# A change to a kernel

A Trainium2 kernel in Tile. Each change is traced through the code before it is run; then its result is given, and at the end why.

## The inputs

From the reference program:

~~~python
D_MODEL = 1024
BATCH = 1
SEQ = 512
DEPTH = 2
CTX_LEN = 256
GRID_W = 64
N_MOD = 6
RMS_EPS = 1e-6
NEG_INF = -1e30
D_POOL = D_MODEL // 2
POOL_WINDOWS = (2, 4, 8, 16)
D_POOL_GROUP = D_POOL // len(POOL_WINDOWS)
NA_HEAD_DIM = 64
D_NA = D_MODEL - D_POOL
NA_HEADS = D_NA // NA_HEAD_DIM
WIN_R = 8
WIN_C = 16
D_IN_EVEN = D_POOL + 3 * D_NA
RW_HEAD = 64
RW_HEADS = D_MODEL // RW_HEAD
DECAY_LORA = 64
AAA_LORA = 64
GATE_LORA = 128
GN_EPS = 64e-5
D_FF = 4 * D_MODEL
DEPTH_2 = 1
MLA_HEADS = 8
MLA_NOPE = 64
MLA_ROPE = 32
MLA_V = 64
MLA_Q_LORA = 512
MLA_KV_LORA = 256
DIL_HEADS = 8
DIL_HEAD_DIM = 64
DIL_PATTERNS = ((128, 1), (512, 4), (2048, 16))
DIL_WIDTH = DIL_HEADS * DIL_HEAD_DIM
MIX_WIDTH = MLA_HEADS * MLA_V + DIL_WIDTH
IN_COLS = MLA_Q_LORA + MLA_KV_LORA + MLA_ROPE + 3 * DIL_WIDTH
D_FF_2 = 2816
CONV_WIDTH = 3
ROPE_THETA = 10000.0
EPS = 1e-6
Q_BLOCK = 128
NEG_INF_2 = -1e30
_drawn_inputs = setup_inputs
def setup_inputs(seed=0):
    out = dict(first_inputs(seed))
    for name, value in second_inputs(seed + 1).items():
        if name != "x":
            out[name + "_2"] = value
    return out
def setup_inputs(seed=0):
    import zlib
    import numpy as np
    out = dict(_drawn_inputs(seed))
    spreads = {}
    factors = {'ev_rpb': 8.0,
     'rw_w1': 8.0,
     'rw_w2': 8.0,
     'rw_a0': 4.463,
     'rw_a1': 5.624,
     'rw_a2': 5.61,
     'rw_kk': 3.672,
     'rw_lnb': 8.0,
     'b_ada_2': 3.474,
     'g_mix_norm_2': 8.0,
     'g_q_lat_2': 8.0,
     'g_kv_lat_2': 8.0,
     'g_mla_q_nope_2': 8.0,
     'g_mla_q_pe_2': 8.0,
     'g_mla_k_nope_2': 8.0,
     'g_mla_k_pe_2': 8.0,
     'g_dil_q_2': 8.0,
     'g_dil_k_2': 8.0,
     'g_ffn_norm_2': 4.488,
     'b_conv_2': 8.0}
    for name, (base, spread) in spreads.items():
        noise = np.random.default_rng([zlib.crc32(name.encode()), seed]).standard_normal(out[name].shape)
        drawn = base * np.exp(spread * noise) if base else spread * noise
        out[name] = jnp.asarray(drawn.astype(out[name].dtype))
    for name, factor in factors.items():
        out[name] = (out[name] * factor).astype(out[name].dtype)
    return out
~~~

## The kernel

This version passes the check below. Parts that the changes do not touch are left out, as marked.

~~~python
import itertools
import math
from contextlib import ExitStack
import numpy as np
import concourse.bass as bass
import concourse.tile as tile
from concourse import mybir
F32 = mybir.dt.float32
F32R = mybir.dt.float32r
BF16 = mybir.dt.bfloat16
I32 = mybir.dt.int32
AF = mybir.ActivationFunctionType
# ... lines 13 to 16 left out
NX, NC_, D = 512, 256, 1024
NT = NX + NC_
# ... lines 19 to 48 left out
def _consts():
# ... lines 50 to 80 left out
    blk = np.concatenate([strict, incl], 1)
# ... lines 82 to 218 left out
class Scan:
    def __init__(self, prog):
# ... lines 221 to 224 left out
        self.fp = self.pool("sc_f", 1, "right")
        self.hp, self.lp = {True: self.pool("sc_h0", 1, "right")}, {True: self.pool("sc_l0", 1, "right")}
        self.sp = self.pool("sc_s", 1, "right")
        self.mscan, self.mdiag = self.const("mscan"), self.const("mdiag")
        self.mreset = self.cp.tile([128, NT], BF16, name="mreset")
        nc.vector.memset(self.mreset, 1.0)
        nc.vector.memset(self.mreset[:, ::CH], 0.0)
        self.P = self.cp.tile([128, 2, NT // CH, 1 + CH], F32, name="P")
# ... lines 233 to 235 left out
        self.al = self.cp.tile([128, 2, 16], F32, name="al")
        self.be = self.cp.tile([128, 2, 16], F32, name="be")
        ka = prog.col("ka", 0, 16)
        for slot in range(2):
            rb, rk = (slice(0, 64), slice(64, 128)) if slot == 0 else (slice(64, 128), slice(0, 64))
            nc.vector.memset(self.al[rb, slot, :], -0.5)
            nc.vector.memset(self.be[rb, slot, :], -0.5)
            nc.vector.tensor_scalar(self.al[rk, slot, :], ka[rk], 0.5, None, ALU.mult)
            nc.vector.tensor_scalar(self.be[rk, slot, :], ka[rk], -0.5, 1.0, ALU.mult, ALU.add)
    def pool(self, name, bufs, side="left"):
        self.pools.append(self.p.tc.alloc_tile_pool(name=name, bufs=bufs, side=side))
        return self.pools[-1]
    def const(self, name):
        o, n = CST[name]
        t = self.cp.tile([128, n], F32, name="c_" + name)
        self.nc.gpsimd.dma_start(t, self.p.i["cst"][:, o:o + n])
        return t
    def late(self):
# ... lines 254 to 256 left out
        self.tmp, self.zp = self.pool("tmp", 3), self.pool("sc_z", 2)
        self.hp[False], self.lp[False] = self.pool("sc_h1", 1), self.pool("sc_l1", 1)
# ... lines 259 to 264 left out
    def front(self, blk):
        nc = self.nc
        C0 = math.exp(-0.5)
        NP = NT // CH
        ident = self.p.cst("ident")
        rows = slice(blk * 128, (blk + 1) * 128)
        fp, P, al, be = self.fp, self.P, self.al, self.be
# ... lines 272 to 279 stand in the diff
        def products(g, hd, Gs, bk):
            p0, na, G = g * 4, 4 if g else 2, Gs[g]
            nc_ = 8 // na
            mask = self.mscan.rearrange("p (a t) -> p a t", a=2)
            for c0 in range(0, 4, nc_):
                cs = slice(c0, c0 + nc_)
# ... lines 286 to 288 left out
                for d in range(2):
                    o = dr[1 - d]
                    nc.vector.tensor_tensor(G[o, d, cs], ps[o, :, d, :], mask[o, 0:1].to_broadcast([64, nc_, CH]), ALU.mult)
                    a, us = d * 64, slice(hd * NP + p0 + c0, hd * NP + p0 + c0 + nc_)
                    nc.scalar.copy(Ld[a:a + 32, us, :], ps[a:a + 32, :, d, :])
                    nc.scalar.copy(Ld[a + 32:a + 64, us, 0:32], ps[a + 32:a + 64, :, d, 32:64])
                if g:
                    nc.vector.tensor_tensor(G[:, 6:8, cs].rearrange("p d c t -> p c d t"), ps[:, :, 2:4, :],
                                            mask[:, 1:2].unsqueeze(1).to_broadcast([128, nc_, 2, CH]), ALU.mult)
# ... lines 298 to 303 left out
        for hd in range(2):
            h = blk * 2 + hd
            def load(name, n, src):
                t = fp.tile([128, n], F32, name=name, tag=name)
                nc.sync.dma_start(t, src[h])
                return t
            base0, base1, rd = load("base0", NT, self.p.b0), load("base1", NT, self.p.b1), load("rdup", NX, self.p.rd)
            s, ta = load("sg", NT, self.p.sd), load("ta", NT, self.p.td)
# ... lines 312 to 324 stand in the diff
            for g in range(3):
                t = fp.tile([128, 4, 2, CH], F32, name="bk", tag="bk", bufs=4)
                gs = slice(g * 4, g * 4 + 4)
                nc.vector.tensor_tensor(t[:, :, 0, :], v3(f0)[:, gs], v3(cs)[:, gs], ALU.mult)
                nc.vector.tensor_tensor(t[:, :, 1, :], v3(ta)[:, gs], v3(cs)[:, gs], ALU.mult)
                bk.append(t)
            Gs = []
            for g in range(3):
                early = blk % 3 == 0
                G = self.hp[early].tile([128, 8 if g else 4, 4, CH], F32, name="G", tag=f"G{g > 0}", bufs=(4 if early else 8) if g else (2 if early else 4))
                gs = slice(g * 256, (g + 1) * 256)
                for d, kk in enumerate((base0, base1)):
                    nc.vector.tensor_tensor(G[:, d], v3(kk[:, gs]), P[:, d, g * 4:(g + 1) * 4, :CH], ALU.mult)
                if g:
                    r = v3(rd[:, (g - 1) * 256:g * 256]).unsqueeze(1).to_broadcast([128, 2, 4, CH])
                    nc.vector.tensor_tensor(G[:, 2:4], r, P[:, :, g * 4:(g + 1) * 4, 1:], ALU.mult)
                Gs.append(G)
            pr = fp.tile([128, NX], F32, name="prod", tag="cs")
            nc.vector.tensor_tensor(pr[0:64, :], rd[0:64, :], ta[0:64, NC_:], ALU.mult)
# ... lines 344 to 350 stand in the diff
                if g < 3:
                    products(g, hd, Gs, bk)
                if g:
                    turn(g - 1, Gs, bk)
        nc.sync.dma_start(self.p.bd[rows, :], vb)
        self.now = blk, heads, Ld, PC
    def rest(self):
        nc = self.nc
        NP = NT // CH
        blk, heads, Ld, PC = self.now
        rows = slice(blk * 128, (blk + 1) * 128)
# ... lines 362 to 365 left out
        tmp = sp.tile([128, 32 * 32], F32, name="Mt", tag="Mt")
        nc.gpsimd.tensor_tensor(Ld[:, :24, :32], Ld[:, :24, :32], self.mdiag.unsqueeze(1).to_broadcast([128, 24, 32]), ALU.mult)
        nc.vector.transpose(M, Ld[:, :, :32].rearrange("p u t -> p t u"))
        for s in range(1, 31):
            a = M[:, s + 1:, s:s + 1].to_broadcast([128, 31 - s, s])
            b = M[:, s:s + 1, :s].to_broadcast([128, 31 - s, s])
            t = tmp[:, :(31 - s) * s].rearrange("p (a b) -> p a b", b=s)
            nc.gpsimd.tensor_tensor(t, a, b, ALU.mult)
            nc.gpsimd.tensor_tensor(M[:, s + 1:, :s], M[:, s + 1:, :s], t, ALU.add)
# ... lines 375 to 383 left out
        for hd in range(2):
            fps = self.p.pt("f")
            for p in range(NP):
                for d in range(2):
                    a, b = d * 64, d * 64 + 32
                    nc.tensor.matmul(fps[b:b + 32, p * 32:(p + 1) * 32], Ld[a:a + 32, hd * NP + p, 32:64], Dd[a:a + 32, hd * NP + p, :],
                                     start=True, stop=True)
            Fs = Ld[:, hd * NP:(hd + 1) * NP, 32:64]
# ... lines 392 to 395 left out
            for p in range(NP):
                for d in range(2):
                    a, b = d * 64, d * 64 + 32
                    nc.tensor.matmul(tps[b:b + 32, p * 32:(p + 1) * 32], Tt[b:b + 32, hd * NP + p, :], Fs[b:b + 32, p, :],
                                     start=True, stop=True)
            for d in range(2):
                b = d * 64 + 32
                nc.scalar.copy(T[b:b + 32, hd * NP:(hd + 1) * NP, 0:32], tps[b:b + 32, :NP * 32].rearrange("p (c k) -> p c k", k=32))
        def fold(g):
            n = 2 if g else 1
            for hd in range(2):
                G = heads[hd][g]
                pp = self.p.pt("f").rearrange("p (c a k) -> p c a k", c=4, a=2)
                for c in range(4):
                    for d in range(2):
                        nc.tensor.matmul(pp[dr[d], c, :n, :], T[dr[d], hd * NP + g * 4 + c, :],
                                         G[dr[d], 4 + d:8:2, c, :] if g else G[dr[d], 2 + d, c, :].unsqueeze(1), start=True, stop=True)
                for d in range(2):
                    o = G[dr[d], 4 + d:8:2] if g else G[dr[d], 2 + d].unsqueeze(1)
                    nc.scalar.copy(o.rearrange("p a c k -> p c a k"), pp[dr[d], :, :n, :])
        Y = self.p.pt("y")
        ZU = [None] * (NP + 1)
        def new_zu(p):
            t = self.zp.tile([128, 2, 2, 2, 64], F32, name="ZU", tag=f"ZU{blk % 2}")
            if p < NP:
                for d in range(2):
                    r = slice(64, 128) if d == 0 else slice(0, 64)
                    src = self.p.vt[d, p * CH:(p + 1) * CH, rows]
                    nc.sync.dma_start(t[r, d].rearrange("p z h k -> p z (h k)"), src.unsqueeze(1).to_broadcast([64, 2, 128]))
# ... lines 425 to 430 left out
        for p in range(NP):
# ... lines 432 to 434 left out
            ps = self.p.pt(f"b{blk % 2}")
            h3 = lambda o: ps[:, o:o + 128].rearrange("p (h k) -> p h k", h=2)
            x3, z3 = h3(0), h3(128)
            for hd in range(2):
                for d in range(2):
                    nc.tensor.matmul(x3[dr[d], hd, :], heads[hd][g][:, d, c, :], zu[:, d, 0, hd, :], start=True, stop=True)
            nc.scalar.copy(zu[dr[0], 0, 1], x3[dr[0]])
            nc.vector.tensor_copy(zu[dr[1], 1, 1], x3[dr[1]])
            if p + 1 < NP:
                for hd in range(2):
                    for d in range(2):
                        nc.tensor.matmul(z3[dr[d], hd, :], self.p.cst("ident")[:, dr[d]], zu[:, d, 0, hd, :], start=True, stop=False)
                        nc.tensor.matmul(z3[dr[d], hd, :], heads[hd][g][:, (4 if g else 2) + d, c, :], zu[:, d, 1, hd, :], start=False, stop=True)
                for d in range(2):
                    nc.vector.tensor_tensor(ZU[p + 1][dr[d], d, 0], z3[dr[d]], PC[dr[d], :, p].unsqueeze(2).to_broadcast([64, 2, 64]), ALU.mult)
            if p >= 4:
                yc = slice((p - 4) * 64, (p - 3) * 64), slice((NP - 1 - p) * 64, (NP - p) * 64)
                for d in range(2):
                    for hd in range(2):
                        tk = slice(None, None, 1 - 2 * d)
                        for i in range(2):
                            nc.tensor.matmul(Y[dr[hd], yc[d]], zu[:, d, i, hd, :], heads[hd][g][:, 2 + 4 * i + d, c, tk],
                                             start=p == 4 and d + i == 0, stop=p == NP - 1 and d + i == 2)
        y = self.tmp.tile([128, NX], F32, name="ysb", tag="t")
        nc.scalar.copy(y, Y)
        if blk == 0:
            self.p.tap("ysum0", y)
        sq = self.tmp.tile([128, 512], F32, name="sq", tag="t")
        nc.scalar.activation(sq, y, AF.Square)
        for tt in range(4):
            nc.tensor.matmul(Y[:, tt * 2:tt * 2 + 2], sq[:, tt * 128:(tt + 1) * 128], self.p.cst("sel64"), start=True, stop=True)
        v = self.p.small.tile([128, 8], F32, name="gnv", tag="gnv")
        nc.vector.tensor_scalar(v, Y[:, :8], 64e-5, None, ALU.add)
        r = self.p.rsqrt_small(v, 8, sqrt=False)
        g = self.tmp.tile([128, NX], F32, name="rb", tag="t")
        bc = self.p.bcast(r, NX, Y, ng=2, rb=g.rearrange("p (t k) -> p t k", k=128))
        vb = sq
        nc.sync.dma_start(vb, self.p.vd[rows, :])
        nc.sync.dma_start(g, self.p.bd[rows, :])
# ... lines 474 to 481 stand in the diff
        self.tc, self.nc, self.i, self.out, self.dbg = tc, tc.nc, ins, out, dbg
        self.stages = stages
        self.side = None
    def tap(self, name, ap):
        if self.dbg is not None and name in self.dbg:
            self.nc.sync.dma_start(self.dbg[name], ap)
    def col(self, name, j=0, n=1):
        o, k = COLS[name]
        return self.cols[:, o + j:o + j + n]
    def cst(self, name):
        o, n = CST[name]
        return self.cstt[:, o:o + n]
    def pt(self, tag, shape=(128, 512)):
        return self.psp[tag].tile(list(shape), F32, name=tag, tag=tag)
    def wload(self, src, n, queue=None):
        raw = self.wrp.tile([128, 2048], F32, name="wr", tag="wr")
# ... lines 498 to 515 left out
    def rsqrt_small(self, v, n, g="", sqrt=True):
# ... lines 517 to 520 left out
        if sqrt:
            nc.scalar.activation(t, v, AF.Sqrt)
            nc.vector.reciprocal(r, t)
        else:
            nc.vector.tensor_scalar(i, v.bitcast(I32), -0.5, float(0x5F3759DF), ALU.mult, ALU.add)
        for _ in range(1 if sqrt else 3):
            nc.vector.scalar_tensor_tensor(t, r, -0.5, r, ALU.mult, ALU.mult)
            nc.vector.tensor_tensor(t, t, v, ALU.mult)
            nc.vector.scalar_tensor_tensor(r, t, 1.5, r, ALU.add, ALU.mult)
        return r
    def bcast(self, r, n, bc=None, ng=1, rb=None):
        nc = self.nc
        nt = n // 128
        rb = rb or self.tmp.tile([128, 4, 128], F32, name="rb", tag="t")
        nc.vector.tensor_copy(rb[:, :nt, :].rearrange("p t (g k) -> p t g k", g=ng),
                              r.rearrange("p (t g) -> p t g", g=ng).unsqueeze(3).to_broadcast([128, nt, ng, 128 // ng]))
        bc = self.pt("st") if bc is None else bc
        for tt in range(nt):
            nc.tensor.matmul(bc[:, tt * 128:(tt + 1) * 128], rb[:, tt, :], self.cst("ident"), start=True, stop=True)
        return bc
    def norms(self):
        self.bp = self.tc.alloc_tile_pool(name=self.uniq("bp"), bufs=3, side="right")
    def uniq(self, name):
        self.nuniq = getattr(self, "nuniq", 0) + 1
        return f"{name}{self.nuniq}"
    def gt(self, g, tag="t", bufs=None):
        return self.bp.tile([128, 256], F32, name=tag, tag=f"{tag}{g}", bufs=bufs)
    def rms_bc(self, blocks, g, eps=1e-6):
        nc = self.nc
        ps = self.pt(f"s{g}")
        acc = self.gt(g, "acc", 1)
        for i, b in enumerate(blocks):
            sq = acc if i == 0 else self.gt(g)
            nc.scalar.activation(sq, b, AF.Square)
            if i:
                nc.gpsimd.tensor_tensor(acc, acc, sq, ALU.add)
        for tt in range(2):
            nc.tensor.transpose(ps[:, 256 + tt * 128:384 + tt * 128], acc[:, tt * 128:(tt + 1) * 128], self.cst("ident"))
        v = self.small.tile([128, 2], F32, name="rms_v", tag=f"rms_v{g}")
        nc.vector.tensor_reduce(v, ps[:, 256:].rearrange("p (t k) -> p t k", t=2), AX.X, ALU.add)
        nc.vector.tensor_scalar(v, v, 1.0 / (128 * len(blocks)), eps, ALU.mult, ALU.add)
        r = self.rsqrt_small(v, 2, g)
        return self.bcast(r, 256, ps, rb=self.gt(g).rearrange("p (t k) -> p t k", t=2))
    def modulate(self, blocks, g, bc, acol, scol, hi, lo, f32=None):
        nc = self.nc
        for i, b in enumerate(blocks):
            t = self.gt(g)
            nc.vector.scalar_tensor_tensor(t, b, acol(i), bc[:, :256], ALU.mult, ALU.mult)
            if f32 is not None:
                nc.scalar.activation(f32(i), t, AF.Identity, bias=scol(i))
                continue
            if scol is None:
                self.split_sb(hi[:, i, :], lo[:, i, :], t)
                continue
            nc.scalar.activation(hi[:, i, :], t, AF.Identity, bias=scol(i))
            nc.vector.scalar_tensor_tensor(lo[:, i, :], t, scol(i), hi[:, i, :], ALU.add, ALU.subtract)
    def residual(self, xs, ys, g, bc, gcol):
        nc = self.nc
        for i, (x, y) in enumerate(zip(xs, ys)):
            t = self.gt(g)
            nc.vector.scalar_tensor_tensor(t, y, gcol(i), bc[:, :256], ALU.mult, ALU.mult)
            nc.vector.tensor_tensor(x, x, t, ALU.add)
    def ada_vec(self, wname, bname, vecs, cgs, mod):
        nc = self.nc
        nv = vecs.shape[2]
        last = None
        for cg in cgs:
            acc = [self.adap.tile([128, 256], F32, name=f"acc{v}", tag=f"acc{v}", bufs=self.ada_bufs) for v in range(nv)]
            for kq in range(4):
                raw = self.adap.tile([128, 2, 256], F32, name="adaw", tag="adaw", bufs=2)
# ... lines 591 to 603 left out
    def ada_step(self, acc, w, s, first, dve):
        nc = self.nc
        if dve:
            if first:
                nc.vector.tensor_scalar(acc, w, s, None, ALU.mult)
            else:
                nc.vector.scalar_tensor_tensor(acc, w, s, acc, ALU.mult, ALU.add)
        elif first:
            nc.scalar.activation(acc, w, AF.Copy, scale=s)
        else:
            t = self.adap.tile([128, 256], F32, name="adat", tag="adat", bufs=3)
            nc.scalar.activation(t, w, AF.Copy, scale=s)
            nc.gpsimd.tensor_tensor(acc, acc, t, ALU.add)
# ... lines 617 to 619 left out
    def ada_sum(self, cg, acc, bname, mod):
        nc = self.nc
        nv = len(acc)
        ps = self.pt(self.adatag)
        for v in range(nv):
            for m in range(2):
                nc.tensor.transpose(ps[:, (m * nv + v) * 128:(m * nv + v + 1) * 128], acc[v][:, m * 128:(m + 1) * 128], self.cst("ident"))
        t = self.small.tile([128, 4], F32, name="ada_t", tag="ada_t")
        nc.vector.tensor_reduce(t[:, :2 * nv], ps[:, :256 * nv].rearrange("p (a b) -> p a b", b=128), AX.X, ALU.add)
        self.ada_bias(t, cg, nv, bname, mod)
    def ada_bias(self, ps, cg, nv, bname, mod):
        self.nc.vector.tensor_tensor(
            mod[:, cg * 2:(cg + 1) * 2, :], ps[:, :2 * nv].rearrange("p (a b) -> p a b", b=nv),
            self.col(bname, cg * 2, 2).unsqueeze(2).to_broadcast([128, 2, nv]), ALU.add)
# ... lines 634 to 643 left out
    def ada_first(self, act, mod):
# ... lines 645 to 650 left out
        for cg in range(8):
            if cg == 3:
                self.load_x()
            raws.append(room[cg] if cg < 6 else self.wrp.tile([128, 2048], F32, name="wr", tag="wr"))
# ... lines 655 to 675 left out
    def run(self):
        tc, nc = self.tc, self.nc
        with ExitStack() as ctx:
            E = ctx.enter_context
# ... lines 680 to 688 left out
            self.cstt = c.tile([128, 128 + 4 + 6 + 64], F32, name="cst")
# ... lines 690 to 711 left out
    def wpools(self, ctx, nr=2, ns=2):
        self.wrp = ctx.enter_context(self.tc.tile_pool(name="wrp", bufs=nr))
# ... lines 714 to 721 left out
    def stream(self, g):
        _, v, n, o = g
        return [self.ctx[:, i, :] if v else self.x[:, i, o:o + n] for i in range(8)]
# ... lines 725 to 743 left out
    def layer0(self):
        tc, nc = self.tc, self.nc
        with ExitStack() as ctx:
            E = ctx.enter_context
# ... lines 748 to 754 left out
            A1 = self.make_cols(0, self.col("ng", 0, 8), 1, 0, True)
# ... lines 756 to 758 left out
            for gi, g in enumerate(self.halves(groups)):
                v = g[1]
                bc = self.rms_bc(self.stream(g), gi)
                self.modulate(self.stream(g), gi, bc, lambda i: A1[:, i, v:v + 1], lambda i: self.mod[0][:, i, v:v + 1],
# ... lines 763 to 769 left out
            y = yp.tile([128, 8, NT], F32, name="y", tag="y")
# ... lines 771 to 778 left out
            bcs = self.mlp(0, h, y, groups)
# ... lines 780 to 783 left out
        return bcs
    def proj_mid(self, layer, wname, cat, y, act, groups):
        nc = self.nc
        G1 = self.make_cols(layer, self.col("ng", layer * 32 + 8, 8), 2, 1, False)
        A2 = self.make_cols(layer, self.col("ng", layer * 32 + 16, 8), 4, 2, True)
        fine = self.halves(groups)
        w, bcs = {}, {}
        h = {}
        def finish(g):
            gi, v = fine.index(g), g[1]
# ... lines 794 to 796 left out
            self.modulate(self.stream(g), gi, bcs.pop(g), lambda i: A2[:, i, v:v + 1],
                          lambda i: self.mod[layer][:, 24 + i, v:v + 1], hs.tok(0, g), hs.tok(1, g))
        for u, g in [(u, g) for u in range(2) for g in groups] + self.pair_order(2, fine):
# ... lines 800 to 803 left out
                ps = self.pt("mm")
                for k in range(8):
                    s = slice(k * 256 + m * 128, k * 256 + (m + 1) * 128)
                    self.mm3(ps[:, :n], (w[u][0][:, s], w[u][1][:, s]), cat(k, g), k == 0, k == 7)
                nc.scalar.copy(y[:, u * 2 + m, o:o + n], ps[:, :n])
            if u == 3:
                gi = fine.index(g)
                yb = [y[:, i, o:o + n] for i in range(8)]
                self.residual(self.stream(g), yb, gi, self.rms_bc(yb, gi), lambda i: G1[:, i, v:v + 1])
                bcs[g] = self.rms_bc(self.stream(g), gi)
                if v:
                    finish(g)
        for g in list(bcs):
            finish(g)
        return lambda k, g: h[g[0]](k, g)
    def mlp(self, layer, h, y, groups):
        tc, nc = self.tc, self.nc
        nt = sum(g[2] for g in groups)
        bcs = []
# ... lines 823 to 825 left out
        with ExitStack() as ctx:
            hp = ctx.enter_context(tc.tile_pool(name="hid", bufs=3))
            tp = ctx.enter_context(tc.tile_pool(name="hidt", bufs=2))
            fine = self.halves(groups)
            for j in range(8):
                fs = [[hp.tile([128, 2, nt], F32R, name=f) for f in ("fh", "fl")] for u in range(2)]
                w = {}
                for u, g in self.pair_order(0, fine) if j == 0 else [(u, g) for u in range(2) for g in groups]:
# ... lines 834 to 847 left out
                if j == 7:
# ... lines 849 to 851 left out
                    G2 = self.make_cols(layer, self.col("ng", layer * 32 + 24, 8), 5, 3, False)
                w = {}
                for u, g in self.pair_order(0, fine) if j == 7 else [(u, g) for u in range(2) for g in groups]:
# ... lines 855 to 857 left out
                    for m in range(4):
# ... lines 859 to 865 left out
                        yb = y[:, u * 4 + m, o:o + n]
                        if j == 0:
                            nc.scalar.copy(yb, ps[:, :n])
                        else:
                            nc.vector.tensor_tensor(yb, ps[:, :n], yb, ALU.add)
                    if j == 7 and u == 1:
                        gi = fine.index(g)
                        yb = [y[:, i, o:o + n] for i in range(8)]
                        self.residual(self.stream(g), yb, gi, self.rms_bc(yb, gi), lambda i: G2[:, i, v:v + 1])
                        bcs.append(self.rms_bc(self.stream(g), gi))
        return bcs
    def even_mixer(self, act, ap, kv, h):
        tc, nc = self.tc, self.nc
        vd = self.dram.tile([NX, 512], F32, name="v_rows")
        ahl = [ap.tile([128, 4, NT], F32R, name=n) for n in ("a_hi", "a_lo")]
        qP = kv.tile([128, 4, NT], F32, name="qP")
        kT = kv.tile([128, 4, NT], F32, name="kT")
        vctx = kv.tile([128, 2, 512], F32, name="vctx")
# ... lines 884 to 904 left out
        with ExitStack() as ctx:
            E = ctx.enter_context
            p1 = E(tc.tile_pool(name="ev1", bufs=2))
            p2 = E(tc.tile_pool(name="ev2", bufs=2))
            pp = E(tc.tile_pool(name="ev", bufs=1))
            po = pp.tile([128, 4, NT], F32, name="po")
# ... lines 911 to 929 left out
            for u in (2, 3):
                w = self.wsplit(self.i["evin"][u])
                for m in range(2):
                    mb = u * 2 + m - 4
                    for g in groups:
# ... lines 935 to 937 left out
                        if g[1]:
                            nc.scalar.activation(qP[:, mb, NX:], ps[:, :n], AF.Copy, scale=0.125)
# ... lines 940 to 992 left out
        ps = self.pt("st")
# ... lines 994 to 1046 left out
    def pv(self, pool, out, es, vs):
# ... lines 1048 to 1050 left out
        for e in es:
            pt = self.pt("b")
            for i in range(n):
                nc.tensor.transpose(pt[:, i * 128:(i + 1) * 128], e[:, i * 128:(i + 1) * 128], self.cst("ident"))
            pT = pool.tile([128, 512], F32, name="pT", tag="pT", bufs=3)
            nc.any.tensor_copy(pT[:, :n * 128], pt[:, :n * 128])
            pTs.append(pT)
# ... lines 1058 to 1061 left out
    def layer1(self, bcs):
        tc, nc = self.tc, self.nc
        dt = lambda n, shape: self.dram.tile(shape, F32, name=n)
        self.b0, self.b1 = dt("b0", [16, 128, NT]), dt("b1", [16, 128, NT])
        self.rd, self.vd = dt("rd", [16, 128, NX]), dt("vd", [D, NX])
        self.vt = dt("vt", [2, NT, D])
        self.zd, self.gd, self.bd = dt("zd", [D, NX]), dt("gd", [D, NX]), dt("bd", [D, NX])
        self.sd, self.td = dt("sd", [16, 128, NT]), dt("td", [16, 128, NT])
        xd = dt("xd", [128, 8, NX])
        scan = self.features(self.make_cols(1, self.col("ng", 32, 8), 1, 0, True), bcs, xd)
        scan.late()
        scan.rest()
        for blk in range(1, 8):
            scan.front(blk)
# ... lines 1076 to 1083 left out
        with ExitStack() as ctx:
            E = ctx.enter_context
# ... lines 1086 to 1098 left out
            bcs = self.mlp(1, h, y, gr)
            self.bp.release()
        self.tap("x1", self.x)
        return bcs
    def features(self, A1, bcs, xd):
        tc, nc = self.tc, self.nc
        pool = lambda name, bufs: tc.alloc_tile_pool(name=self.uniq(name), bufs=bufs)
        self.wsp = pool("wsp", 2)
        mp, p2, hp = pool("l1m", 1), pool("l1f", 2), pool("l1h", 1)
        hx, hc = hp.tile([128, 8, NX + 2], F32, name="hx"), hp.tile([128, 8, NC_ + 2], F32, name="hc")
        xx, xc = hp.tile([128, 8, NX], F32, name="xx"), hp.tile([128, 8, NC_], F32, name="xc")
        for t, n in ((hx, NX), (hc, NC_)):
            nc.gpsimd.memset(t[:, :, 0:1], 0.0)
            nc.gpsimd.memset(t[:, :, n + 1:n + 2], 0.0)
        self.wrp = pool("wrp", 2)
        self.norms()
        gi = 0
        for gg, h, d in zip(self.groups(), (hc, hx), (xc, xx)):
            for g in self.halves((gg,)):
                _, v, n, o = g
                o = 1 if v else o + 1
                gi += 1
                self.modulate(self.stream(g), gi - 1, bcs[gi - 1], lambda i: A1[:, i, v:v + 1], lambda i: self.mod[1][:, i, v:v + 1], None, None,
                              f32=lambda i: h[:, i, o:o + n])
            n = gg[2]
            for i in range(8):
                nc.vector.tensor_tensor(d[:, i, :], h[:, i, 0:n], h[:, i, 2:n + 2], ALU.add)
                nc.vector.scalar_tensor_tensor(d[:, i, :], d[:, i, :], 0.5, h[:, i, 1:n + 1], ALU.mult, ALU.subtract)
        self.bp.release()
        nc.sync.dma_start(xd, self.x)
        self.xp.release()
        lp = pool("l1l", 1)
        self.tmp = pool("tmp", 3)
        self.psum(mm=4, st=3, a=1)
        def mix(j, groups):
            hi = mp.tile([128, 8, NT], F32R, name="mixh", tag="mixh")
            lo = mp.tile([128, 8, NT], F32R, name="mixl", tag="mixl")
            for i in range(8):
                for g, v, n, o in groups:
                    h, d = (hc, xc) if g == "c" else (hx, xx)
                    t = self.tmp.tile([128, 512], F32, name="mix_t", tag="t")
                    nc.vector.scalar_tensor_tensor(t[:, :n], d[:, i, :], self.col("mu", j * 8 + i), h[:, i, 1:n + 1], ALU.mult, ALU.add)
# ... lines 1141 to 1152 left out
        def evac_dir(dst, func):
            def f(g, n, ps):
                o = 0 if g == "c" else NC_
# ... lines 1156 to 1158 left out
        def split(t, n):
            hi, lo = (lp.tile([128, NT], F32R, name=k, tag=k) for k in ("lr_hi", "lr_lo"))
            self.split_sb(hi[:, :n], lo[:, :n], t[:, :n])
            return hi, lo
        def lora2(wname, t, bias, dst, sigmoid):
            hi, lo = split(t, NT)
            w = self.wsplit(self.i[wname])
            for h in range(16):
                s = slice(h * 128, (h + 1) * 128)
                u = p2.tile([128, NT], F32, name="lr_out", tag=("kblk", "kkblk", "rev")[h % 3])
                for o, n in ((0, 512), (512, 256)):
                    ps = self.pt("mm")
                    self.mm3(ps[:, :n], (w[0][:, s], w[1][:, s]), (hi[:, o:o + n], lo[:, o:o + n]))
                    nc.scalar.activation(u[:, o:o + n], ps[:, :n], AF.Tanh, scale=0.5, bias=bias[:, h:h + 1])
                if sigmoid:
                    nc.gpsimd.tensor_scalar(u, u, 0.5, 0.5, ALU.mult, ALU.add)
                nc.sync.dma_start(dst[h], u)
        hw = lp.tile([128, 2, 16], F32, name="hw")
        nc.vector.tensor_scalar(hw[:, 0, :], self.col("w0", 0, 16), 0.5, None, ALU.mult)
        nc.vector.tensor_scalar(hw[:, 1, :], self.col("a0", 0, 16), 0.5, None, ALU.mult)
        cmat = mp.tile([128, 128], F32, name="cmat")
        o, n = CST["cmat"]
        nc.gpsimd.dma_start(cmat, self.i["cst"][:, o:o + n])
        def hidden():
            return p2.tile([128, NT], F32, name="lr", tag="rev")
# ... lines 1184 to 1203 left out
        def rev(src, n, b, fwd, bwd):
            r = p2.tile([128, NT], F32, name="rev", tag="rev")
            if n == NT:
                nc.gpsimd.tensor_copy(r[:, 0:NC_][:, ::-1], src[:, 0:NC_])
                nc.gpsimd.tensor_copy(r[:, NC_:NT][:, ::-1], src[:, NC_:NT])
# ... lines 1209 to 1212 left out
        def proj(hi, lo, wname, groups, evac):
            for u in range(4):
                w = self.wsplit(self.i[wname][u])
                for m in range(2):
                    pss = []
                    for g, v, n, o in groups:
# ... lines 1219 to 1222 left out
                        pss.append(ps)
                    evac(u * 2 + m, pss)
        def evac_k(b, pss):
            t = p2.tile([128, NT], F32, name="kblk", tag="kblk")
            kk = p2.tile([128, NT], F32, name="kkblk", tag="kkblk")
            kc = self.col("kk", b)
            ss = self.pt("st")
            for i, (ps, o, n) in enumerate(((pss[0], 0, NC_), (pss[1], NC_, NX))):
                nc.scalar.copy(t[:, o:o + n], ps[:, :n])
                sq = self.tmp.tile([128, 512], F32, name="sq", tag="t")
                nc.scalar.activation(sq[:, :n], ps[:, :n], AF.Square, scale=kc)
                for tt in range(n // 128):
                    c = (o // 128 + tt) * 2
                    nc.tensor.matmul(ss[:, c:c + 2], sq[:, tt * 128:(tt + 1) * 128], self.cst("sel1"), start=True, stop=True)
# ... lines 1237 to 1239 left out
            for o, n in ((0, NC_), (NC_, NX)):
                bc = self.bcast(r[:, o // 64:(o + n) // 64], n, ng=2)
                nc.vector.scalar_tensor_tensor(kk[:, o:o + n], t[:, o:o + n], kc, bc[:, :n], ALU.mult, ALU.mult)
            rev(t, NT, b, self.b1, self.b0)
            rev(kk, NT, b, self.b0, self.b1)
        proj(*mix(2, both), "wk", both, evac_k)
        def evac_r(b, pss):
            t = p2.tile([128, NT], F32, name="rblk", tag="kblk")
# ... lines 1248 to 1250 left out
        def evac_v(b, pss):
            t = p2.tile([128, NT], F32, name="vblk", tag="kblk")
            for ps, o, n in ((pss[0], 0, NC_), (pss[1], NC_, NX)):
                nc.scalar.copy(t[:, o:o + n], ps[:, :n])
            nc.sync.dma_start(self.vd[b * 128:(b + 1) * 128, :], t[:, NC_:])
            r = p2.tile([128, NT], F32, name="rev", tag="rev")
            nc.gpsimd.tensor_copy(r[:, 0:NC_][:, ::-1], t[:, 0:NC_])
            nc.gpsimd.tensor_copy(r[:, NC_:NT][:, ::-1], t[:, NC_:NT])
            for d, src in enumerate((t, r)):
                vt = p2.tile([128, 6, 128], F32, name="vtb", tag="kkblk")
                for t0, tn in ((0, 2), (2, 4)):
                    pt = self.pt("v")
                    for tt in range(tn):
                        nc.tensor.matmul(pt[:, tt * 128:(tt + 1) * 128], src[:, (t0 + tt) * 128:(t0 + tt + 1) * 128], cmat, start=True, stop=True)
                    nc.scalar.copy(vt[:, t0:t0 + tn, :], pt[:, :tn * 128].rearrange("p (t k) -> p t k", k=128))
                nc.sync.dma_start(self.vt[d, :, b * 128:(b + 1) * 128].rearrange("(t p) k -> p t k", p=128), vt)
        hi, lo = mix(3, both)
        for q in (self.tmp, lp, self.wrp, hp):
            q.release()
        self.wrp = pool("wrp", 1)
        self.psum(a=3, f=1, mm=3, v=1)
        scan = Scan(self)
        scan.front(0)
        proj(hi, lo, "wv", both, evac_v)
        for q in (self.wrp, p2, mp, self.wsp):
            q.release()
        return scan
    def dense(self, ps, n, w, stride, off, act, o=0):
# ... lines 1279 to 1283 left out
    def rope_tables(self, p, t2, which):
# ... lines 1285 to 1287 left out
        f, sg = self.ropec["invf" + which], self.ropec["sgn" + which]
        nc.vector.tensor_scalar(ang, self.posf, f, None, ALU.mult)
        magic = 1.5 * 2.0 ** 23
        nc.vector.tensor_scalar(k, ang, 1.0 / (2 * math.pi), magic, ALU.mult, ALU.add)
        nc.vector.tensor_scalar(k, k, magic, None, ALU.subtract)
        rest = 2 * math.pi
        for bits in (5, 18, 28, 52):
            c = math.floor(rest * 2.0 ** bits) / 2.0 ** bits
            rest -= c
            nc.vector.scalar_tensor_tensor(ang, k, -c, ang, ALU.mult, ALU.add)
# ... lines 1298 to 1302 left out
        nc.vector.tensor_scalar(sin, sin, sg, None, ALU.mult)
        nc.vector.tensor_scalar(k, ang, math.pi / 2, -2 * math.pi, ALU.is_gt, ALU.mult)
        nc.vector.scalar_tensor_tensor(ang, ang, math.pi / 2, k, ALU.add, ALU.add)
# ... lines 1306 to 1308 left out
    def head_norm(self, t2, ps, sel, gcol, dst, rows=slice(0, 128)):
# ... lines 1310 to 1312 left out
        sq = self.tmp.tile([128, 512], F32, name="sq", tag="t")
        nc.scalar.activation(sq, ps, AF.Square)
        ss = self.pt("st")
        for tt in range(4):
            nc.tensor.matmul(ss[:, tt * 2:tt * 2 + 2], sq[:, tt * 128:(tt + 1) * 128], sel, start=True, stop=True)
        v = self.small.tile([128, 8], F32, name="hnv", tag="gnv")
        nc.vector.tensor_scalar(v, ss[:, :8], 1e-6, None, ALU.add)
        bc = self.bcast(self.rsqrt_small(v, 8), NX, ng=2)
        nc.vector.scalar_tensor_tensor(dst[rows], t[rows], gcol[rows], bc[rows], ALU.mult, ALU.mult)
    def rope(self, t2, q, rot, cos, sin, dst, rows=slice(0, 128)):
        nc = self.nc
        ps = self.pt("a")
        nc.tensor.matmul(ps, rot, q, start=True, stop=True)
# ... lines 1326 to 1328 left out
        nc.vector.tensor_tensor(dst[rows], q[rows], t[rows], ALU.add)
    def stage2(self, bcs):
# ... lines 1331 to 1333 left out
        with ExitStack() as ctx:
            E = ctx.enter_context
# ... lines 1336 to 1352 left out
            with ExitStack() as ctx2:
                E2 = ctx2.enter_context
                self.wpools(ctx2)
                self.tmp = E2(tc.tile_pool(name="tmp", bufs=3))
# ... lines 1357 to 1379 left out
                for u in range(9):
# ... lines 1381 to 1400 left out
                    if u == 2:
                        for o, k, hh, ll, gn in ((0, 4, qlh, qll, "gql"), (4, 2, kvh, kvl, "gkl")):
                            for gi, g in enumerate(xg):
                                ts = slice(g[3], g[3] + 256)
                                bl = [lat[:, o + i, ts] for i in range(k)]
                                bc = self.rms_bc(bl, gi)
# ... lines 1407 to 1411 left out
            with ExitStack() as ctx2:
                E2 = ctx2.enter_context
                self.wpools(ctx2)
                self.tmp = E2(tc.tile_pool(name="tmp", bufs=3))
# ... lines 1416 to 1466 left out
        with ExitStack() as ctx:
            E = ctx.enter_context
# ... lines 1469 to 1474 left out
            for gi, g in enumerate(xg):
                bc = self.rms_bc(self.stream(g), gi)
# ... lines 1477 to 1479 left out
            hp = E(tc.tile_pool(name="s2hid", bufs=14))
# ... lines 1481 to 1557 left out
~~~

## The check

Each version is built for the chip and then run in the instruction-level simulator with its race detector on. The run must end, and the outputs must be finite and agree with the reference within bounds. A version can fail by a data race, a semaphore race, a deadlock, NaN or inf, wrong values, a read of memory that it has not written, or a refusal by the build. The simulator fills memory that was never written with NaN and refuses most reads of bytes that still belong to an earlier tile. Tile gives a tile its slot at its first write; tiles of one tag take their slots in the order in which the code first writes them, while other ready work may be reordered; a deadlock over slots is found when the kernel is built.

## Change 1, to the kernel above

~~~diff
--- before.py
+++ after.py
@@ -272,8 +272,6 @@
         Ld = self.lp[blk % 2 == 0].tile([128, 32, 64], F32, name="Ld", tag="Ld")
         nc.gpsimd.memset(Ld[:, 24:, :], 0.0)
         vb = fp.tile([128, NX], F32, name="vb", tag="vb")
-        rk = fp.tile([128, 2, 64], F32, name="rk", tag="rk")
-        nc.gpsimd.tensor_copy(rk, self.p.col("rk", blk * 2, 2).unsqueeze(2).to_broadcast([128, 2, 64]))
         dr = (slice(0, 64), slice(64, 128))
         PC = self.cp0.tile([128, 2, NP], F32, name="PC", tag="PC", bufs=3)
         heads = []
@@ -312,13 +310,13 @@
             cs = fp.tile([128, NT], F32, name="cs", tag="cs")
             v3 = lambda t: t.rearrange("p (c t) -> p c t", t=CH)
             nc.vector.tensor_tensor_scan(cs, self.mreset, s, 0.0, ALU.mult, ALU.add)
+            f0 = fp.tile([128, NT], F32, name="f0", tag="sg")
+            nc.scalar.activation(f0, ta, AF.Identity, scale=al[:, 0, h:h + 1], bias=be[:, 0, h:h + 1])
+            nc.scalar.activation(ta, ta, AF.Identity, scale=al[:, 1, h:h + 1], bias=be[:, 1, h:h + 1])
             for d in range(2):
                 nc.scalar.activation(P[dr[d], d, :, 1:], v3(cs)[dr[d]], AF.Exp, scale=-C0)
                 nc.vector.tensor_copy(PC[dr[d], hd, :], P[dr[d], d, :, CH])
             nc.scalar.activation(cs, cs, AF.Exp, scale=C0)
-            f0 = fp.tile([128, NT], F32, name="f0", tag="sg")
-            nc.scalar.activation(f0, ta, AF.Identity, scale=al[:, 0, h:h + 1], bias=be[:, 0, h:h + 1])
-            nc.scalar.activation(ta, ta, AF.Identity, scale=al[:, 1, h:h + 1], bias=be[:, 1, h:h + 1])
             nc.vector.tensor_tensor(f0, f0, base0, ALU.mult)
             nc.vector.tensor_tensor(ta, ta, base1, ALU.mult)
             bk = []
@@ -344,7 +342,7 @@
             nc.vector.tensor_tensor(pr[64:128, :][:, ::-1], rd[64:128, :], f0[64:128, NC_:], ALU.mult)
             bon = self.p.pt("a")
             vr = slice(hd * 64, hd * 64 + 64)
-            nc.tensor.matmul(bon[vr, :], rk[:, hd, :], pr, start=True, stop=True)
+            nc.tensor.matmul(bon[vr, :], self.p.col("rk", h).to_broadcast([128, 64]), pr, start=True, stop=True)
             nc.scalar.copy(vb[vr, :], bon[vr, :])
             heads.append(Gs)
             for g in range(4):
@@ -474,8 +472,8 @@
         nc.gpsimd.tensor_tensor(vb, vb, g, ALU.mult)
         nc.sync.dma_start(g, self.p.gd[rows, :])
         nc.vector.scalar_tensor_tensor(y, y, self.p.col("lng", blk), bc, ALU.mult, ALU.mult)
-        nc.vector.scalar_tensor_tensor(y, y, self.p.col("lnb", blk), vb, ALU.add, ALU.add)
-        nc.vector.tensor_tensor(y, y, g, ALU.mult)
+        nc.gpsimd.scalar_tensor_tensor(y, y, self.p.col("lnb", blk), vb, ALU.add, ALU.add)
+        nc.gpsimd.tensor_tensor(y, y, g, ALU.mult)
         nc.sync.dma_start(self.p.zd[rows, :], y)
 class Prog:
     def __init__(self, tc, ins, out, dbg=None, stages=(0, 1, 2)):
~~~

### Trace

1. Hunks in order.
 - In `front`, the `rk` tile (pool `sc_f`, tag "rk", [128, 2, 64] F32) and the `nc.gpsimd.tensor_copy` that fills it go away.
 - In the head loop, `f0` (tag "sg") and the two Identity activations on `ta` move ahead of the `P` exponentials, the `PC` copies and the Exp on `cs`.
 - The `bon` matmul takes `self.p.col("rk", h).to_broadcast([128, 64])` as its stationary operand.
 - In `rest`, the `lnb` scalar_tensor_tensor and the final multiply by `g` move from VectorE to GpSimd.

2. Does any reader of the removed tile remain? Its only printed reader was `rk[:, hd, :]` in the matmul, and that line is replaced. The old wait from GpSimd to TensorE goes with the copy. The new operand is a slice of `self.cols`, which the same phase already reads through `self.p.col("lng", blk)`. Its load is left out, but the removed copy read the same bytes at the same point, so Tile tracks the same producer.

3. Is the column the right one? Before, head `hd` took column `blk * 2 + hd`; now it takes `h = blk * 2 + hd`. For blk 0 that gives 0 and 1, for blk 3 it gives 6 and 7, for blk 7 it gives 14 and 15. The values match at each trip.

4. Are the shape and access of the matmul legal? `col` gives [128, 1], and broadcasting gives [128, 64] with free step 0 and dim 0 stepping one row over 128 partitions. The contraction is 128 against `pr` [128, 512], and the output `bon[vr, :]` is 64 partitions starting at 0 or 64, with 512 fp32 = 2048 bytes, one bank. The Trainium skill takes partitions from dim 0 only and treats later dims as element steps; a step of 0 there names no partition. All 64 stationary columns equal the column value, exactly what the copied tile held. The memory is SBUF, which TensorE reads.

5. Does `f0` overwrite `s` too early? Both use tag "sg" in a pool of one buffer. The last reader of `s` is `nc.vector.tensor_tensor_scan(cs, self.mreset, s, ...)`, printed before the first write of `f0` in either version. ScalarE therefore waits for the scan's release. The first write order of the tag stays s, f0, s, f0: head 0, then head 1, and on to blk 7. Head 1's `s` load waits for head 0's last `f0` readers: the `bk` products and the `pr` line.

6. Does the moved pair disturb `ta` or `cs`? `f0` reads `ta` before the in-place Identity overwrites it, the same order as before. Neither instruction reads `cs` or `P`. The first Exp still reads raw `cs` for d = 0 and 1, then `nc.scalar.activation(cs, cs, AF.Exp, scale=C0)` replaces it. The `P` copies into `PC` follow their activations. Could ScalarE now wait on something behind it? `f0` needs the `ta` load and the scan, and neither needs the later exponentials, so no cycle forms.

7. The tail of `rest`: are all operands reachable by GpSimd? `y`, `vb` (= `sq`) and `g` come from SBUF pool `tmp`, and the `lnb` column is SBUF. The PSUM operand `bc` is consumed by the preceding line, which stays on `nc.vector`. GpSimd has no PSUM access, and it gets none here.

8. Data order there: VectorE writes `y`; GpSimd adds `lnb` and `vb`, with `vb` from the earlier GpSimd product; then it multiplies by `g` after the `gd` DMA. The two GpSimd instructions work on identical partitions, so each core reads its own 16. Tile generates the semaphore from VectorE, from the DMA and to the store `self.p.zd[rows, :]`. Tag "t" still has three slots for y, sq and g.

9. Is `scalar_tensor_tensor` with a pointer scalar accepted on GpSimd? The printed code uses it only on `nc.vector`, while GpSimd gets tensor_tensor, tensor_scalar, tensor_copy and memset; `ada_step` even splits such an operation over ScalarE and GpSimd. The Trainium skill does not say that GpSimd lacks it, and calls GpSimd the slower engine for elementwise work. A refusal cannot be derived, though this stays open.

10. Values are unchanged: the tail computes (y + lnb) + vb, then times g, in the same order. No ordering or slot fault was found. The riskiest new access is the GpSimd `scalar_tensor_tensor`, whose operands are all SBUF with `bc` left to VectorE. The forecast is a pass, with a build refusal as the main alternative.

Verdict before the run: it passes the check (chance of passing: 69 in 100).

### Result

The version was refused by the build.

~~~text
ValueError: I-14461: Engine Pool is invalid for TensorScalarPtr instruction. Must be DVE. A scalar_tensor_tensor runs only on the Vector engine (DVE), and the compiler refuses the program. Use nc.vector.scalar_tensor_tensor
  line 1552, in kernel: Prog(tc, ins, out).run()
  line 693, in run: self.stage2(self.layer1(self.layer0()))
  line 1071, in layer1: scan.rest()
  line 475, in rest: nc.gpsimd.scalar_tensor_tensor(y, y, self.p.col("lnb", blk), vb, ALU.add, ALU.add)
~~~

## Trying a fix

Step 9 of the trace raised this fault and left it open: the refusal names Engine Pool for a TensorScalarPtr instruction, and its last line is the `lnb` `nc.gpsimd.scalar_tensor_tensor` that the change moved in `rest`. That operation must go back to `nc.vector`; the multiply by `g` may stay.

~~~diff
--- before.py
+++ after.py
@@ -473,5 +473,5 @@
         nc.sync.dma_start(g, self.p.gd[rows, :])
         nc.vector.scalar_tensor_tensor(y, y, self.p.col("lng", blk), bc, ALU.mult, ALU.mult)
-        nc.gpsimd.scalar_tensor_tensor(y, y, self.p.col("lnb", blk), vb, ALU.add, ALU.add)
+        nc.vector.scalar_tensor_tensor(y, y, self.p.col("lnb", blk), vb, ALU.add, ALU.add)
         nc.gpsimd.tensor_tensor(y, y, g, ALU.mult)
         nc.sync.dma_start(self.p.zd[rows, :], y)
~~~

With the `lnb` line on VectorE, no printed `scalar_tensor_tensor` is left on GpSimd, and `tensor_tensor` on GpSimd already stands in the passing kernel. Tile orders the last multiply after VectorE's `y`. The build stopped in the first `rest`, so a second fault could hide later; the likeliest is the step-0 stationary operand of the `bon` matmul, though `front(0)` was already traced without complaint. No tile or space total grows. Chance of passing: 87 in 100.

The patched version passed the check.

The patched version passed, though it was not run on a chip. The patch cures the fault: `scalar_tensor_tensor` is back on the engine that has it. It gives up only that line's move to GpSimd; the multiply by `g` stays there, and the reordered `f0` activations and the broadcast operand of the `bon` matmul stay too. The run passed these together and tested none of them alone.

## Why change 1 failed

The deciding rule comes from the build's message: a `scalar_tensor_tensor` runs only on the Vector engine. Memory and shapes play no part, since `y`, `vb` and the `lnb` column are all in SBUF. Before the change every printed `scalar_tensor_tensor` stood on `nc.vector`, and GpSimd got only operations such as `nc.gpsimd.tensor_tensor(vb, vb, g, ALU.mult)`, which protected these lines.

On a chip. The build refuses this version, so no program exists and nothing reaches a chip.

The trace in hindsight. Step 9 asked the right question about the right line and left it unsettled, and the verdict then leaned to a pass. It noted that the printed code has `scalar_tensor_tensor` "only on `nc.vector`", then went on with "A refusal cannot be derived, though this stays open." Nothing it cited showed that GpSimd takes the instruction.

The printed code gave strong evidence, short of proof, and step 9 named its place without weighing it. In `ada_step`, the `dve` branch uses `nc.vector.scalar_tensor_tensor(acc, w, s, acc, ALU.mult, ALU.add)`. The other branch does the same sum as a ScalarE scale followed by `nc.gpsimd.tensor_tensor(acc, acc, t, ALU.add)`: two instructions where a fused one on GpSimd would have been shorter.

Step 10 then rightly called this the riskiest access, but rested on its operands being in SBUF, which answers a different question from whether the engine has the instruction. Steps 2 to 6, on the broadcast operand and the moved activations, do not bear on the refusal; the patched version keeps both and passed.

To carry over. When a change moves an instruction to another engine, check that the engine accepts that very instruction, apart from whether it can reach the operands; a `scalar_tensor_tensor` belongs on `nc.vector`, even where GpSimd takes `tensor_tensor`.
